# A change to a kernel

A Trainium2 kernel in raw Bass. Each change is traced through the code before it is run; then its result is given, and at the end why.

## The inputs

From the reference program:

~~~python
D_MODEL = 1024
BATCH = 1
SEQ = 512
DEPTH = 2
HEAD_DIM = 64
ROPE_THETA = 10000.0
NORM_EPS = 1e-6
D_FF = 4 * D_MODEL
Q_BLOCK = 128
A_HEADS = D_MODEL // (2 * HEAD_DIM)
IDX_HEADS = 4
DSA_TOPK = 256
B_HEADS = D_MODEL // (2 * HEAD_DIM)
B_KV_GROUPS = 2
CMP_BLOCK = 32
CMP_STRIDE = 16
CMP_HIDDEN = 256
SLC_BLOCK = 64
SLC_TOPN = 16
WINDOW = 512
C_HEADS = D_MODEL // (2 * HEAD_DIM)
EVEN_SPLITS = (A_HEADS * HEAD_DIM, HEAD_DIM, HEAD_DIM, IDX_HEADS * HEAD_DIM, HEAD_DIM, IDX_HEADS, B_HEADS * HEAD_DIM, 6 * B_KV_GROUPS * HEAD_DIM, 3 * B_HEADS)
EVEN_IN = sum(EVEN_SPLITS)
EVEN_MIX = (A_HEADS + B_HEADS) * HEAD_DIM
ODD_MIX = C_HEADS * 2 * HEAD_DIM
ODD_IN = 3 * ODD_MIX
DEPTH_2 = 1
GRID_W = 64
N_META = 16
EPS = 1e-6
NA_HEADS = 8
NA_HEAD_DIM = 64
NA_WIDTH = NA_HEADS * NA_HEAD_DIM
NA_WIN_H = 8
NA_WIN_W = 16
HG_HEADS = 4
HG_DK = 128
HG_DV = 128
HG_KDIM = HG_HEADS * HG_DK
HG_VDIM = HG_HEADS * HG_DV
HG_CHUNK = 16
D_FF_2 = 4 * D_MODEL
IN_COLS = sum(IN_SPLIT)
def setup_inputs(seed=0):
    out = dict(first_inputs(seed))
    for name, value in second_inputs(seed + 1).items():
        if name != "x":
            out[name + "_2"] = value
    return out
def setup_inputs(seed=0):
    import zlib
    import numpy as np
    out = dict(_drawn_inputs(seed))
    spreads = {}
    factors = {'even_cmp_pe': 7.324,
     'odd_lambda': 8.0,
     'hg_norm_2': 3.653,
     'na_rpb_2': 8.0,
     'hg_lb_logits_2': 5.391}
    for name, (base, spread) in spreads.items():
        noise = np.random.default_rng([zlib.crc32(name.encode()), seed]).standard_normal(out[name].shape)
        drawn = base * np.exp(spread * noise) if base else spread * noise
        out[name] = jnp.asarray(drawn.astype(out[name].dtype))
    for name, factor in factors.items():
        out[name] = (out[name] * factor).astype(out[name].dtype)
    return out
~~~

## The kernel

This version passes the check below. Parts that the changes do not touch are left out, as marked.

~~~python
import math
from contextlib import ExitStack
import numpy as np
import concourse.bass as bass
from concourse import mybir
F32 = mybir.dt.float32
BF16 = mybir.dt.bfloat16
U8 = mybir.dt.uint8
R32 = mybir.dt.float32r
ALU = mybir.AluOpType
ACT = mybir.ActivationFunctionType
AX = mybir.AxisListType
T = 512
D = 1024
NT = 4
KT = 8
META = 16
# ... lines 18 to 53 left out
        same = (q[:, None] // (2 * m)) == (q[None, :] // (2 * m))
# ... lines 55 to 65 left out
class Signal:
# ... lines 67 to 69 left out
    def next(self, *names):
        self.n += self.by
        for name in names:
            assert Signal.counting or self.n <= self.values[name], name
            if Signal.counting:
                self.values[name] = self.n
        return self.sem, self.by
    def at(self, name):
        return self.sem, 1 if Signal.counting else self.values[name]
    def now(self, back=0):
        return self.sem, max(self.n - back * self.by, 1)
# ... lines 81 to 86 left out
def run(*programs):
    for p in programs:
        for _ in p:
            pass
def beside(main, other, n):
    for _ in main:
        for _ in range(n):
            next(other, None)
        yield
    for _ in other:
        yield
def build(nc, ins, out):
    ctx = ExitStack()
    with ctx:
        def sb(name, shape, dt=F32):
            return ctx.enter_context(nc.sbuf_tensor(name, shape, dt))[tuple(slice(None) for _ in shape)]
# ... lines 103 to 107 left out
        banks = ctx.enter_context(nc.psum_tensor("banks", [128, 8, 512], F32))[:, :, :]
        bank = [banks[:, i, :] for i in range(8)]
        h = sb("h", [128, NT, D])
        rows = sb("rows", [NROWS, 128])
        ident = sb("k_c_ident", [128, 128])
# ... lines 113 to 122 left out
        WL = [sb(f"wl{i}", [128, 2048], R32) for i in range(2)]
        ARENA = 17920
        arena_at = nc.sbuf_base
        big = sb("big", [128, ARENA])
        hTr = nc.alloc_sbuf_tensor_at("hTr", [128, 16384], R32, offset=arena_at)[:, :]
        cols = sb("cols", [128, 128])
# ... lines 129 to 136 stand in the diff
        cosT = sb("k_c_cos", [128, T])
        sinT = sb("k_c_sin", [128, T])
        rotm = sb("k_c_rot", [128, 128])
# ... lines 140 to 143 left out
        winm = sb("k_c_win", [128, 64])
        lb = sb("lb", [128, 2, 2, 4])
        xs = [big[:, ARENA - (i + 1) * D:ARENA - i * D] for i in range(NT)]
        def region(at, shape):
            n = int(np.prod(shape[1:]))
            assert at + n <= ARENA, (at, shape)
            v = big[0:shape[0], at:at + n]
            return v.rearrange("p (a b) -> p a b", b=shape[2]) if len(shape) == 3 else v
        def regions(at, *shapes):
            views = []
            for shape in shapes:
                views.append(region(at, shape))
                at += int(np.prod(shape[1:]))
            return views, at
# ... lines 158 to 165 left out
        win_in, zero_in, pad_in = signal("win_in", 16), signal("zero_in", 16), signal("pad_in", 16)
        bias_in = [signal(f"bias_in{i}", 16) for i in range(2)]
        hgain_in, stored = signal("hgain_in", 16), signal("stored", 16)
        p_mm, p_turn, p_rot = signal("p_mm"), signal("p_turn"), signal("p_rot")
        p_score, p_flip, p_out, p_cmp, p_hg = [signal(n) for n in ("p_score", "p_flip", "p_out", "p_cmp", "p_hg")]
        a_hi, a_sq, a_part, a_keep, a_rope = [signal(n) for n in ("a_hi", "a_sq", "a_part", "a_keep", "a_rope")]
        a_up, a_exp, a_flip, a_misc, a_hg = [signal(n) for n in ("a_up", "a_exp", "a_flip", "a_misc", "a_hg")]
        v_lo, v_add, v_part, v_keep, v_rope = [signal(n) for n in ("v_lo", "v_add", "v_part", "v_keep", "v_rope")]
        v_norm, v_up, v_max, v_prob, v_top = [signal(n) for n in ("v_norm", "v_up", "v_max", "v_prob", "v_top")]
        v_misc, v_hg = signal("v_misc"), signal("v_hg")
        g_pow, g_cos, g_up, g_misc, g_hg = [signal(n) for n in ("g_pow", "g_cos", "g_up", "g_misc", "g_hg")]
# ... lines 177 to 185 left out
        def tm_piece(key, name, k0, c0, raw=False):
# ... lines 187 to 191 left out
        for k0 in (0, 4):
# ... lines 193 to 206 left out
        for c in range(2):
            src = ins["even_w_out"][:, c * 512:(c + 1) * 512]
# ... lines 209 to 253 left out
        def take(pe, key):
            kts, ncols, _, raw = SPEC[key]
            if Signal.counting:
                ORDER.append(key)
                if not raw:
                    SPLITS.append(key)
            if raw:
                pe.wait_ge(*piece_in[ORDER.index(key) % 2].at(key))
                return stage_of(key).rearrange("p (k n) -> p k n", n=ncols)
            pe.wait_ge(*v_lo.at(key))
            return [x.rearrange("p (k n) -> p k n", n=ncols) for x in halves_of(key)]
        at_split = {}
        def split(e, key, ahead=1):
# ... lines 267 to 284 left out
        engine = {}
# ... lines 286 to 297 left out
        def products(pe, outp, pairs, start, stop):
            n = len(pairs)
            for k, (lh, ll, rh, rl) in enumerate(pairs):
                for m, (x, y) in enumerate(((lh, rh), (lh, rl), (ll, rh))):
                    t = pe.matmul(outp, x, y, start=(start and k == 0 and m == 0), stop=(stop and k == n - 1 and m == 2))
            return t
        def tokens(k, t0, n):
            if t0 == T:
                return uMh[:, k, 0:n], uMl[:, k, 0:n]
            return uTh[:, k, t0:t0 + n], uTl[:, k, t0:t0 + n]
        def fm(pe, outp, w, c0, tag, n0=0, n=T):
            wh, wl = w
            for k in range(KT):
                if tag is not None:
                    pe.wait_ge(*v_part.at((tag, k)))
                t = products(pe, outp, [(wh[:, k, c0:c0 + 128], wl[:, k, c0:c0 + 128], *tokens(k, n0, n))],
                             k == 0, k == KT - 1)
            return t
        def tm(pe, outp, w, t0, part, ncols, k0):
            wh, wl = w
            return products(pe, outp, [(*tokens(k0 + k, t0, part), wh[:, k, 0:ncols], wl[:, k, 0:ncols])
                                       for k in range(4)], k0 == 0, k0 == 4)
# ... lines 320 to 336 left out
        def act_norm(act, tag, gname, g0):
            act.wait_ge(*v_misc.at("cols"))
            for k in range(KT):
                act.wait_ge(*p_turn.at((tag, k)))
                act.activation(uTh[:, k, 0:T], bank[k], ACT.Copy, scale=col(gname, g0 + k)).then_inc(*a_part.next((tag, k)))
            yield
# ... lines 343 to 374 left out
        def pool_norm(pool, tag, twice=False):
            for i in range(NT):
                pool.wait_ge(*v_norm.at((tag, "ms", i)))
                pool.tensor_tensor(nrm[:, i, 5:6], nrm[:, i, 4:5], half[:, 0:1], ALU.pow).then_inc(*g_pow.next((tag, i)))
                if twice:
                    pool.wait_ge(*v_norm.at((tag, "ms2", i)))
                    pool.tensor_tensor(nrm[:, i, 8:9], nrm[:, i, 7:8], half[:, 0:1], ALU.pow).then_inc(
                        *g_pow.next((tag, "2", i)))
            yield
        def pe_add(pe, tag, lhs, nk, ready, free, banks=range(8)):
# ... lines 385 to 400 left out
        def act_add(act, tag, nk, norm=None, gain=False, scratch=None):
# ... lines 402 to 415 left out
        def dve_add(dve, tag, nk, norm=None, gain=False, banks=range(8)):
# ... lines 417 to 494 left out
                def free(pe, c, i):
                    if q < 3:
                        pe.wait_ge(*a_up.at((tag, "relu", q + 1, c * 4 + i)))
                    else:
                        pe.wait_ge(*v_add.at(((tag, "down", 2), c, i)))
# ... lines 500 to 517 left out
        def pool_mlp(pool, tag):
            for q in range(4):
                yield from pool_up(pool, tag, q)
# ... lines 521 to 603 left out
        (qaT, kaT, va, qiT, kiT, qbT, kcT, ksT, vsb, kwT, vcT, vw), at = regions(
            0, [128, 4, T], [128, T], [128, 4, 64], [128, 2, T], [128, T], [128, 4, T], [128, T], [128, T],
            [128, 4, 128], [128, T], [128, T], [128, 4, 128])
# ... lines 607 to 610 left out
        (X_0, X_1, cH, cG, w2s, kcc, vcc), _ = regions(X0, [128, 2, T], [128, 2, T], [128, 4, 62], [128, 4, 62],
                                                      [128, 4, 64], [128, 32], [128, 8, 64])
        X = (X_0, X_1)
# ... lines 614 to 1131 left out
            def free(pe, c, i):
                if c:
                    pe.wait_ge(*v_part.at(("dsa", 3)))
                elif i == 0:
                    pe.wait_ge(*v_rope.at("qa3"))
                else:
                    pe.wait_ge(*a_exp.at(("even", N_UNITS - 1 if i == 3 else N_UNITS - 2, 1)))
            return pe_add(pe, ("out0",), lhs, 8, ready, free, OUT0_BANKS)
        (QT, KTt, V, OQ, lm, lamb, lv, subg, PD0, PD1, PD2, TD0, TD1), _ = regions(
            0, [128, 8, T], [128, 8, T], [128, 4, D], [128, 2, T], [128, 128], [128, 256], [128, 4], [128, 1],
            [128, 528], [128, 528], [128, 528], [128, 528], [128, 528])
# ... lines 1143 to 1223 left out
            dve.tensor_tensor(uMl, meta_y, uMh.bitcast(F32), ALU.subtract).then_inc(*v_part.next("meta"))
# ... lines 1225 to 1350 left out
        def dve_diff_max(dve, n):
            hh, i = DIFF[n]
            for c in range(2):
                dve.wait_ge(*p_score.at(("diff", n, c)))
                dve.tensor_reduce(small[n % 16][:, c:c + 1], diff_bank(n, c)[:, 0:(i + 1) * 128], AX.X, ALU.max,
                                  negate=True).then_inc(*v_max.next(("diff", n, c)))
        def act_diff_exp(act, n):
            hh, i = DIFF[n]
            w, m = (i + 1) * 128, small[n % 16]
            for c in range(2):
# ... lines 1361 to 1366 left out
                act.activation(diff_p(n, c)[:, 0:w], diff_bank(n, c)[:, 0:w], ACT.Exp, bias=m[:, c:c + 1],
                               accum_out=m[:, 2 + c:3 + c]).then_inc(*a_exp.next(("diff", n, c)))
# ... lines 1369 to 1457 left out
        def pe_diff(pe):
            N = len(DIFF)
# ... lines 1460 to 1475 left out
        def act_diff(act):
            N = len(DIFF)
# ... lines 1478 to 1493 left out
        def dve_diff(dve):
            N = len(DIFF)
# ... lines 1496 to 1521 left out
        def pe_out1(pe):
# ... lines 1523 to 1526 left out
            def free(pe, c, i):
                if c:
                    pe.wait_ge(*v_part.at(("rows", 7)))
                elif i < 2:
                    pe.wait_ge(*v_rope.at("dq7"))
                else:
                    pe.wait_ge(*a_exp.at(("diff", 31, 1)))
            return pe_add(pe, ("out1",), lhs, 8, ready, free, OUT1_BANKS)
        (nq, nk, nv, nbr), at = regions(0, [128, 4, T], [128, 4, T + META], [128, 4, T], [128, 2, 896])
        HG0 = 2048
        HG1 = max(at, HG0 + 7040)
        (hv, hsg, hq, nvm, hvm, ST, oh), _ = regions(
            HG1, [128, 4, T], [128, 4, T], [128, 4, T], [META, T], [META, T], [128, 8, 128], [128, 4, 128])
        onT, ohT = nq, hq
        pad = nc.dram_tensor("pad", (8, 15, 128), F32, kind="Internal").ap()
        def pe_nq(pe):
            for f in range(4):
                if f % 2 == 0:
                    w = take(pe, ("nq", f // 2))
                t = fm(pe, bank[f % 4], w, f % 2 * 128, "n4" if f == 0 else None)
                t.then_inc(*p_mm.next(("nq", f), *([("free", ("nq", f // 2))] if f % 2 else [])))
                yield
        def dve_nq(dve):
            for f in range(4):
                if f % 2 == 0:
                    split("dve", ("nq", f // 2))
                    dve.wait_ge(*p_mm.at(("nq", f)))
                    dve.tensor_scalar(nq[:, f, :], bank[f][:, ::-1], 0.125, None, ALU.mult).then_inc(*v_keep.next(("nq", f)))
                yield
        def act_nq(act):
            for f in range(4):
                if f % 2 == 0:
                    split("act", ("nq", f // 2))
                else:
                    act.wait_ge(*p_mm.at(("nq", f)))
                    act.activation(nq[:, f, :], bank[f][:, ::-1], ACT.Copy, scale=0.125).then_inc(*a_keep.next(("nq", f)))
                yield
        def kept(f, name):
            return (a_keep if f % 2 else v_keep).at((name, f))
        def pe_nk(pe):
            for f in range(4):
                if f % 2 == 0:
                    w = take(pe, ("nk", f // 2))
                pe.wait_ge(*kept(f, "nq"))
                fm(pe, bank[f], w, f % 2 * 128, None).then_inc(*p_mm.next(("nk", f)))
                t = fm(pe, bank[4 + f][:, 0:META], w, f % 2 * 128, None, T, META)
                t.then_inc(*p_mm.next(("nk", f, "meta"), *([("free", ("nk", f // 2))] if f % 2 else [])))
                yield
        def dve_nk(dve):
            for f in range(4):
                if f % 2 == 0:
                    split("dve", ("nk", f // 2))
                    dve.wait_ge(*p_mm.at(("nk", f, "meta")))
                    dve.tensor_copy(nk[:, f, 0:T], bank[f])
                    dve.tensor_copy(nk[:, f, T:T + META], bank[4 + f][:, 0:META]).then_inc(*v_keep.next(("nk", f)))
                yield
        def act_nk(act):
            for f in range(4):
                if f % 2 == 0:
                    split("act", ("nk", f // 2))
                else:
                    act.wait_ge(*p_mm.at(("nk", f, "meta")))
# ... lines 1589 to 1635 stand in the diff
            pool.dma_start(pad.rearrange("h a b -> (h a) b"), ins["c_zero"]).then_inc(*zero_in.next("zero"))
            pool.wait_ge(*zero_in.at("zero"))
# ... lines 1638 to 1767 stand in the diff
            sets = []
            for d in range(2):
                views, at = regions(at, *[[128, T if c == 1 or (c == 0 and d) else T + META] for c in range(3)])
                sets.append(views)
            FQK.append(sets)
        assert at <= HG1
# ... lines 1774 to 1777 left out
        def dve_bounds(dve):
            dve.tensor_tensor(lb[:, :, 0, :], lg[:, :, 1, :], lg[:, :, 0, :], ALU.subtract)
            dve.tensor_tensor(lb[:, :, 1, :], lg[:, :, 0, :], lg[:, :, 1, :], ALU.subtract).then_inc(*v_hg.next("lb0"))
            dve.wait_ge(*a_hg.at("lb"))
            dve.tensor_scalar(lb, lb, 1.0, None, ALU.add).then_inc(*v_hg.next("lb1"))
            dve.wait_ge(*v_hg.now())
            dve.reciprocal(lb, lb).then_inc(*v_hg.next("lb"))
            yield
        def act_bounds(act):
# ... lines 1787 to 1854 stand in the diff
        def pe_z_free(pe, hd, x):
            n = 4 * hd + x - 2
            if n < 0:
                pe.wait_ge(*v_hg.at(("hq", 3)))
            elif n % 4 == 3:
                pe.wait_ge(*v_hg.at((n // 4, "diag")))
            else:
                pe.wait_ge(*a_hg.at((n // 4, "k", n % 4)))
        def pe_gates(pe, hd):
            wh, wl = take(pe, ("z", hd))
# ... lines 1865 to 1889 left out
        def act_gates(act, hd):
            split("act", ("z", hd))
            for x, (d, c0, n) in enumerate(GATES):
                F_, Q_, K_ = FQK[hd % 2][d]
# ... lines 1894 to 1913 left out
        def dve_gates(dve, hd):
            split("dve", ("z", hd))
            for x, (d, c0, n) in enumerate(GATES):
                F_, Q_, K_ = FQK[hd % 2][d]
# ... lines 1918 to 1936 left out
        def pool_gates(pool, hd):
            for x in range(3):
# ... lines 1939 to 1943 left out
                if x == 2:
                    F_, Q_, K_ = FQK[hd % 2][0]
# ... lines 1946 to 1958 left out
        def pe_levels(pe, hd):
            for li in range(7):
                for d in range(2):
                    F_, Q_, K_ = FQK[hd % 2][d]
# ... lines 1963 to 1993 left out
        def pool_levels(pool, hd):
            for li in range(7):
                for d in range(2):
# ... lines 1997 to 2002 left out
                    qv = pairs(Q_, T, m)[:, :, qs, :]
# ... lines 2004 to 2132 left out
            dve.tensor_tensor(oh, oh, r.unsqueeze(2).to_broadcast([128, 4, 128]), ALU.mult).then_inc(*v_hg.next((hd, "on")))
# ... lines 2134 to 2253 left out
        def pe_out2(pe):
            def ready(pe, g):
                pe.wait_ge(*v_part.at(("mix", g * 4 + 3)))
            def free(pe, c, i):
                pe.wait_ge(*v_part.at(("mix", 3)))
# ... lines 2259 to 2297 left out
        def pe_program(pe):
            pe.wait_ge(*rows_in.at("rows"))
            pe.wait_ge(*ident_in.at("ident"))
            pe.transpose(bank[7][:, 0:NROWS], rows[:, :], ident[0:NROWS, 0:NROWS]).then_inc(*p_turn.next("cols"))
# ... lines 2302 to 2309 left out
            for x in range(3):
                pe_er(pe, *divmod(2 + x, 3))
            run(pe_compressed(pe), pe_even(pe))
            run(pe_norm(pe, "n1"), pe_mlp(pe, "mlp0", "n1"))
# ... lines 2314 to 2320 stand in the diff
        def act_program(act):
            engine["act"], at_split["act"] = act, 0
            run(act_squares(act, "n0"))
            split("act", ORDER[0], 0)
            run(act_norm(act, "n0", "mix_norm_g", 0), act_rope(act, r_index))
# ... lines 2326 to 2331 left out
            act_er(act, 1)
            run(act_even(act), act_add(act, ("out0",), 8, "n1", False, (P[3], P[4])))
            run(act_norm(act, "n1", "mlp_norm_g", 0), act_mlp(act, "mlp0", "n2"))
# ... lines 2335 to 2342 stand in the diff
            run(act_norm(act, "n5", "norm_mlp_2", 0), act_mlp(act, "mlp2", "final"))
        def dve_program(dve):
# ... lines 2345 to 2356 left out
            split("dve", ("w1", 1, 1))
            dve_gelu(dve)
            run(dve_compressed(dve), dve_even(dve), dve_add(dve, ("out0",), 8, "n1", False, OUT0_BANKS))
            run(dve_norm(dve, "n1", "mlp_norm_g", 0), dve_mlp(dve, "mlp0", "n2"))
            run(dve_norm(dve, "n2", "mix_norm_g", 8), dve_meta(dve), dve_values(dve), dve_lambda(dve))
# ... lines 2362 to 2369 stand in the diff
            run(dve_norm(dve, "n5", "norm_mlp_2", 0), dve_mlp(dve, "mlp2", "final"), dve_final(dve))
        def pool_program(pool):
            pool.dma_start(big[:, X0 + 1792:X0 + 1920], ins["c_causal"]).then_inc(*masks_in.next("masks"))
            pool.dma_start(big[:, X0 + 1920:X0 + 2048], ins["c_cmp"]).then_inc(*masks_in.next("masks"))
            pool.wait_ge(*v_misc.at("half"))
            run(pool_norm(pool, "n0"))
            pool.wait_ge(*masks_in.at("masks"))
            pool.wait_ge(*ident_in.at("ident"))
            pool.tensor_copy(causal, big[:, X0 + 1792:X0 + 1920])
            pool.tensor_copy(cmpm, big[:, X0 + 1920:X0 + 2048])
            pool.tensor_copy(identb, ident).then_inc(*g_misc.next("masks"))
            pool.wait_ge(*piece_in[1].at(ORDER[1]))
            pool.dma_start(big[:, X0:X0 + 1792], ins["c_lev"]).then_inc(*lev_in.next("lev"))
            pool.wait_ge(*lev_in.at("lev"))
            pool.tensor_copy(lev, big[:, X0:X0 + 1792]).then_inc(*g_misc.next("lev"))
# ... lines 2385 to 2390 left out
            run(pool_norm(pool, "n1"), pool_mlp(pool, "mlp0"), pool_norm(pool, "n2"), pool_lambda(pool))
            run(pool_meta(pool), pool_diff(pool))
# ... lines 2393 to 2400 stand in the diff
            pool.wait_ge(*p_turn.at(("n5", 7)))
            pool.dma_start(fgain, bass.AP(ins["norm_final_2"].tensor, 0, [[0, 128], [1, D]])).then_inc(*gain_in.next("final"))
            run(pool_mlp(pool, "mlp2"), pool_norm(pool, "final"))
# ... lines 2404 to 2428 left out
def kernel(**inputs):
# ... lines 2430 to 2435 left out
    for n, a in arrays.items():
        ins[n] = nc.dram_tensor(n, a.shape, mybir.dt.from_np(a.dtype), kind="ExternalInput").ap()
# ... lines 2438 to 2448 left out
~~~

## The check

Each version is built for the chip and then run in the instruction-level simulator with its race detector on. The run must end, and the outputs must be finite and agree with the reference within bounds. A version can fail by a data race, a semaphore race, a deadlock, NaN or inf, wrong values, a read of memory that it has not written, or a refusal by the build. The simulator fills memory that was never written with NaN and refuses most reads of bytes that still belong to an earlier tile.

## Change 1, to the kernel above

~~~diff
--- before.py
+++ after.py
@@ -129,8 +129,10 @@
         lev = sb("lev", [128, 14 * 128], U8)
         nrm = sb("nrm", [128, NT, 16])
         small = [sb(f"sm{i}", [128, 16]) for i in range(16)]
-        P = [sb(f"p{i}", [128, 528]) for i in range(5)]
-        TT = [sb(f"t{i}", [128, 528]) for i in range(4)]
+        PP = sb("p", [128, 5, 528])
+        TP = sb("t", [128, 4, 528])
+        P = [PP[:, i, :] for i in range(5)]
+        TT = [TP[:, i, :] for i in range(4)]
         q_at = nc.sbuf_base
         Q = [sb(f"q{i}", [128, D]) for i in range(2)]
         Qr = nc.alloc_sbuf_tensor_at("qr", [128, 2 * D], R32, offset=q_at)[:, :]
@@ -1589,47 +1591,36 @@
                     act.activation(nk[:, f, 0:T], bank[f], ACT.Copy)
                     act.activation(nk[:, f, T:T + META], bank[4 + f][:, 0:META], ACT.Copy).then_inc(*a_keep.next(("nk", f)))
                 yield
-        TOK_BANKS = {"nv": (0, 1, 2, 3, 4), "hv": (5, 6, 7, 0, 1), "hg": (2, 3, 4, 5)}
-        def pe_tok(pe, tag, free):
-            bks = TOK_BANKS[tag]
+        def pe_nv(pe):
             for k0 in (0, 4):
-                w = take(pe, (tag, k0))
-                for i, b in enumerate(bks):
+                w = take(pe, ("nv", k0))
+                for i in range(NT + 1):
+                    part = 128 if i < NT else META
                     if k0 == 0:
-                        free(pe, i)
-                    part = 128 if i < NT else META
-                    t = tm(pe, bank[b][0:part, :], w, i * 128, part, 512, k0)
-                    names = [(tag, i)] if k0 else []
-                    if i == len(bks) - 1:
-                        names.append(("free", (tag, k0)))
+                        pe.wait_ge(*kept(i % 4, "nk"))
+                    t = tm(pe, bank[i][0:part, :], w, i * 128, part, 512, k0)
+                    names = [("nv", i)] if k0 else []
+                    if i == NT:
+                        names.append(("free", ("nv", k0)))
                     if names:
                         t.then_inc(*p_mm.next(*names))
             yield
-        def pe_nv(pe):
-            def free(pe, i):
-                pe.wait_ge(*kept(i if i < 4 else 0, "nk"))
-            return pe_tok(pe, "nv", free)
-        def keep_bank(tag, i):
-            dest, meta = {"nv": (nv, nvm), "hv": (hv, hvm)}[tag]
-            b = bank[TOK_BANKS[tag][i]]
-            return (dest[:, i, :], b) if i < NT else (meta, b[0:META, :])
-        def act_tok(act, tag):
+        def act_nv(act):
             for k0 in (0, 4):
-                split("act", (tag, k0))
+                split("act", ("nv", k0))
             for i in (1, 3):
-                dest, b = keep_bank(tag, i)
-                act.wait_ge(*p_mm.at((tag, i)))
-                act.activation(dest, b, ACT.Copy).then_inc(*a_keep.next((tag, i)))
-            yield
-        def dve_tok(dve, tag):
+                act.wait_ge(*p_mm.at(("nv", i)))
+                act.activation(nv[:, i, :], bank[i], ACT.Copy).then_inc(*a_keep.next(("nv", i)))
+            yield
+        def dve_nv(dve):
             for k0 in (0, 4):
-                split("dve", (tag, k0))
+                split("dve", ("nv", k0))
             for i in (0, 2, 4):
-                dest, b = keep_bank(tag, i)
-                dve.wait_ge(*p_mm.at((tag, i)))
-                dve.tensor_copy(dest, b).then_inc(*v_keep.next((tag, i)))
-            yield
-        NB = [nbr[:, i, :] for i in range(2)]
+                dve.wait_ge(*p_mm.at(("nv", i)))
+                dve.tensor_copy(nv[:, i, :] if i < NT else nvm, bank[i] if i < NT else bank[i][0:META, :]).then_inc(
+                    *v_keep.next(("nv", i)))
+            yield
+        NB = [nbr[:, 0, :], nbr[:, 1, :], Q[1][:, 0:896], big[:, 8000:8896]]
         def pool_pad(pool):
             pool.wait_ge(*p_turn.at(("n4", 7)))
             pool.dma_start(winm, ins["c_win"]).then_inc(*win_in.next("win"))
@@ -1638,130 +1629,214 @@
             pool.dma_start(pad[:, :, 48:79], ins["na_rpb_2"].rearrange("o h a b -> (o h) a b")).then_inc(*pad_in.next("pad"))
             pool.wait_ge(*pad_in.at("pad"))
             yield
-        def pool_bias(pool):
-            for hh in range(8):
-                b = NB[hh % 2]
-                if hh >= 2:
-                    pool.wait_ge(*v_max.at(("na", (hh - 2) * 4 + 3, "s")))
-                for e2 in range(2):
-                    src = bass.AP(pad.tensor, hh * 15 * 128 + e2 * 128, [[1, 64], [128, 14], [1, 64]])
-                    pool.dma_start(b[e2 * 64:(e2 + 1) * 64, :].rearrange("p (a b) -> p a b", b=64), src).then_inc(
-                        *bias_in[hh % 2].next(("bias", hh)))
-                if hh == 0:
-                    pool.wait_ge(*win_in.at("win"))
-                pool.wait_ge(*bias_in[hh % 2].at(("bias", hh)))
-                bv = b.rearrange("p (a b) -> p a b", b=64)
-                pool.tensor_tensor(bv, bv, winm.unsqueeze(1).to_broadcast([128, 14, 64]), ALU.add).then_inc(
-                    *g_misc.next(("bias", hh)))
-                yield
-        NA = [(hh, i) for hh in range(8) for i in range(NT)]
-        def na_p(n):
-            return P[n % 5]
-        def na_rows(hh):
-            return slice((hh % 2) * 64, (hh % 2) * 64 + 64)
+        def pool_bias(pool, hh):
+            b = NB[hh % 4]
+            if hh >= 4:
+                pool.wait_ge(*v_max.at(("na", (hh // 2 - 2) * 4 + 3, "s")))
+            elif hh == 2:
+                pool.wait_ge(*v_norm.at(("n4", 3)))
+            for e2 in range(2):
+                src = bass.AP(pad.tensor, hh * 15 * 128 + e2 * 128, [[1, 64], [128, 14], [1, 64]])
+                pool.dma_start(b[e2 * 64:(e2 + 1) * 64, :].rearrange("p (a b) -> p a b", b=64), src).then_inc(
+                    *bias_in[hh % 2].next(("bias", hh)))
+            if hh == 0:
+                pool.wait_ge(*win_in.at("win"))
+            pool.wait_ge(*bias_in[hh % 2].at(("bias", hh)))
+            bv = b.rearrange("p (a b) -> p a b", b=64)
+            pool.tensor_tensor(bv, bv, winm.unsqueeze(1).to_broadcast([128, 14, 64]), ALU.add).then_inc(
+                *g_misc.next(("bias", hh)))
+        NA = [(f, i) for f in range(4) for i in range(NT)]
+        JOBS = [("hq", f) for f in range(4)] + [("hv", i) for i in range(NT + 1)] + [("hg", i) for i in range(NT)]
+        NA_STEPS = len(NA) + 2
+        JOBS_AT = [[] for _ in range(NA_STEPS)]
+        for x in range(2 * len(JOBS)):
+            JOBS_AT[x * (NA_STEPS - 1) // (2 * len(JOBS))].append(divmod(x, 2))
+        job_w = {}
+        def job_bank(jb):
+            kind, x = JOBS[jb]
+            return bank[6 + jb % 2][0:META, :] if x == NT else bank[6 + jb % 2]
+        def job_kept(jb):
+            return (a_keep if jb % 2 else v_keep).at(("job", jb))
+        def pe_job(pe, jb, hf):
+            kind, x = JOBS[jb]
+            if hf == 0:
+                pe.wait_ge(*(job_kept(jb - 2) if jb >= 2 else kept(2 + jb, "nk")))
+            names = [("job", jb)] if hf else []
+            if kind == "hq":
+                if hf == 0 and x % 2 == 0:
+                    job_w[kind] = take(pe, (kind, x // 2))
+                wh, wl = job_w[kind]
+                s = slice(x % 2 * 128, (x % 2 + 1) * 128)
+                t = products(pe, job_bank(jb), [(wh[:, k, s], wl[:, k, s], *tokens(k, 0, T))
+                                                for k in range(hf * 4, hf * 4 + 4)], hf == 0, hf == 1)
+                if hf and x % 2:
+                    names.append(("free", (kind, x // 2)))
+            else:
+                if x == 0:
+                    job_w[kind, hf] = take(pe, (kind, hf * 4))
+                t = tm(pe, job_bank(jb), job_w[kind, hf], x * 128, 128 if x < NT else META, 512, hf * 4)
+                if jb + 1 == len(JOBS) or JOBS[jb + 1][0] != kind:
+                    names.append(("free", (kind, hf * 4)))
+            if names:
+                t.then_inc(*p_mm.next(*names))
+        def job_dest(jb):
+            kind, x = JOBS[jb]
+            return hvm if x == NT else {"hq": hq, "hv": hv, "hg": hsg}[kind][:, x, :]
+        def act_job(act, jb):
+            if jb % 2:
+                act.wait_ge(*p_mm.at(("job", jb)))
+                act.activation(job_dest(jb), job_bank(jb), ACT.Copy).then_inc(*a_keep.next(("job", jb)))
+        def dve_job(dve, jb):
+            if jb % 2 == 0:
+                dve.wait_ge(*p_mm.at(("job", jb)))
+                dve.tensor_copy(job_dest(jb), job_bank(jb)).then_inc(*v_keep.next(("job", jb)))
+        def jobs_done(n):
+            return [jb for jb, hf in JOBS_AT[n - 1] if hf] if 0 < n <= NA_STEPS else []
+        def split_jobs(name, n):
+            for jb, hf in JOBS_AT[n] if n < NA_STEPS else ():
+                kind, x = JOBS[jb]
+                if kind == "hq" and hf == 0 and x % 2 == 0:
+                    split(name, (kind, x // 2))
+                elif kind != "hq" and x == 0:
+                    split(name, (kind, hf * 4))
+        def na_pair(n):
+            return PP[:, 2 * (n % 2):2 * (n % 2) + 2, :]
+        def na_turned(n):
+            return TP[:, 2 * (n % 2):2 * (n % 2) + 2, 0:T]
+        def na_meta(n):
+            return P[4][0:META, (n % 2) * 256:(n % 2 + 1) * 256]
+        NA_META = bank[2][:, 0:2 * META]
+        NA_META_T = bank[2][0:META, 256:512]
         def pe_na_scores(pe, n):
-            hh, i = NA[n]
-            p, f = na_rows(hh), hh // 2
-            qv = nq[p, f, T - (i + 1) * 128:T - i * 128]
-            b0, b1 = bank[2 * n % 4], bank[(2 * n + 1) % 4]
+            f, i = NA[n]
             if n == 0:
-                for x in range(4):
+                for x in range(3):
                     pe.wait_ge(*kept(x, "nv"))
-                pe.wait_ge(*v_keep.at(("nv", 4)))
-            if n >= 2:
-                pe.wait_ge(*v_max.at(("na", n - 2, "s")))
-            pe.matmul(b0, qv, nk[p, f, 0:T], start=True, stop=True)
-            pe.matmul(b1[:, 0:META], qv, nk[p, f, T:T + META], start=True, stop=True).then_inc(*p_score.next(("na", n)))
+            else:
+                pe.wait_ge(*v_max.at(("na", n - 1, "s")))
+            qv = [nq[g * 64:(g + 1) * 64, f, T - (i + 1) * 128:T - i * 128] for g in range(2)]
+            for g in range(2):
+                pe.matmul(bank[g], qv[g], nk[g * 64:(g + 1) * 64, f, 0:T], start=True, stop=True)
+            for g in range(2):
+                t = pe.matmul(NA_META[:, g * META:(g + 1) * META], qv[g], nk[g * 64:(g + 1) * 64, f, T:T + META],
+                              start=True, stop=True)
+            t.then_inc(*p_score.next(("na", n)))
         def dve_na_max(dve, n):
-            hh, i = NA[n]
-            q, m = na_p(n), small[n % 16]
+            f, i = NA[n]
+            q, m = na_pair(n), small[n % 16]
             o = (6 - 2 * i) * 64
             dve.wait_ge(*p_score.at(("na", n)))
             if i == 0:
-                dve.wait_ge(*g_misc.at(("bias", hh)))
-            if n >= 5:
-                dve.wait_ge(*p_flip.at(("na", n - 5)))
-            dve.tensor_tensor(q[:, 0:T], bank[2 * n % 4], NB[hh % 2][:, o:o + T], ALU.add)
-            dve.tensor_copy(q[:, T:T + META], bank[(2 * n + 1) % 4][:, 0:META]).then_inc(*v_max.next(("na", n, "s")))
+                dve.wait_ge(*g_misc.at(("bias", 2 * f + 1)))
+            if n >= 2:
+                dve.wait_ge(*p_flip.at(("na", n - 2)))
+            for g in range(2):
+                dve.tensor_tensor(q[:, g, 0:T], bank[g], NB[(2 * f + g) % 4][:, o:o + T], ALU.add)
+            dve.tensor_copy(q[:, :, T:T + META], NA_META.rearrange("p (g n) -> p g n", g=2)).then_inc(
+                *v_max.next(("na", n, "s")))
             dve.wait_ge(*v_max.now())
-            dve.tensor_reduce(m[:, 0:1], q, AX.X, ALU.max, negate=True).then_inc(*v_max.next(("na", n)))
+            dve.tensor_reduce(m[:, 0:2], q, AX.X, ALU.max, negate=True).then_inc(*v_max.next(("na", n)))
         def act_na_exp(act, n):
-            q, m = na_p(n), small[n % 16]
+            q, m = na_pair(n), small[n % 16]
             act.wait_ge(*v_max.at(("na", n)))
-            act.activation(q, q, ACT.Exp, bias=m[:, 0:1], accum_out=m[:, 1:2]).then_inc(*a_exp.next(("na", n)))
+            for g in range(2):
+                act.activation(q[:, g, :], q[:, g, :], ACT.Exp, bias=m[:, g:g + 1], accum_out=m[:, 2 + g:3 + g]).then_inc(
+                    *a_exp.next(("na", n, g)))
         def dve_na_prob(dve, n):
-            q, m = na_p(n), small[n % 16]
-            dve.wait_ge(*a_exp.at(("na", n)))
-            dve.reciprocal(m[:, 2:3], m[:, 1:2]).then_inc(*v_prob.next(("na", n, "r")))
+            q, m = na_pair(n), small[n % 16]
+            dve.wait_ge(*a_exp.at(("na", n, 1)))
+            dve.reciprocal(m[:, 4:6], m[:, 2:4]).then_inc(*v_prob.next(("na", n, "r")))
             dve.wait_ge(*v_prob.now())
-            dve.tensor_scalar(q, q, m[:, 2:3], None, ALU.mult).then_inc(*v_prob.next(("na", n)))
+            for g in range(2):
+                t = dve.tensor_scalar(q[:, g, :], q[:, g, :], m[:, 4 + g:5 + g], None, ALU.mult)
+            t.then_inc(*v_prob.next(("na", n)))
         def pe_na_flip(pe, n):
-            q = na_p(n)
+            q = na_pair(n)
             pe.wait_ge(*v_prob.at(("na", n)))
-            if n >= 1:
+            if n:
                 pe.wait_ge(*a_flip.at(("na", n - 1)))
                 pe.wait_ge(*v_misc.at(("na", n - 1)))
-            for k in range(4):
-                pe.transpose(bank[4][:, k * 128:(k + 1) * 128], q[:, k * 128:(k + 1) * 128], ident)
-            pe.transpose(bank[5][0:META, 0:128], q[:, T:T + META], ident).then_inc(*p_flip.next(("na", n)))
+            else:
+                pe.wait_ge(*kept(3, "nv"))
+                pe.wait_ge(*v_keep.at(("nv", 4)))
+            for g in range(2):
+                for k in range(4):
+                    s = slice(k * 128, (k + 1) * 128)
+                    pe.transpose(bank[3 + g][:, s], q[:, g, s], ident)
+            for g in range(2):
+                t = pe.transpose(NA_META_T[:, g * 128:(g + 1) * 128], q[:, g, T:T + META], ident)
+            t.then_inc(*p_flip.next(("na", n)))
         def act_na_flip(act, n):
             act.wait_ge(*p_flip.at(("na", n)))
             if n >= 2:
                 act.wait_ge(*p_out.at(("na", n - 2)))
-            act.activation(TT[2 * n % 4][:, 0:T], bank[4], ACT.Copy).then_inc(*a_flip.next(("na", n)))
+            act.activation(na_turned(n), banks[:, 3:5, :], ACT.Copy).then_inc(*a_flip.next(("na", n)))
         def dve_na_flip(dve, n):
             dve.wait_ge(*p_flip.at(("na", n)))
             if n >= 2:
                 dve.wait_ge(*p_out.at(("na", n - 2)))
-            dve.tensor_copy(TT[(2 * n + 1) % 4][0:META, 0:128], bank[5][0:META, 0:128]).then_inc(*v_misc.next(("na", n)))
+            dve.tensor_copy(na_meta(n), NA_META_T).then_inc(*v_misc.next(("na", n)))
         def pe_na_out(pe, n):
-            hh, i = NA[n]
-            f = hh // 2
-            o = bank[6 + f % 2][na_rows(hh), T - (i + 1) * 128:T - i * 128]
+            f, i = NA[n]
             pe.wait_ge(*a_flip.at(("na", n)))
             pe.wait_ge(*v_misc.at(("na", n)))
-            if f >= 2 and n % 8 == 0:
-                pe.wait_ge(*a_keep.at(("on", f - 2)))
+            if i == 0:
+                pe.wait_ge(*(a_keep.at(("on", f - 1)) if f else kept(1, "nk")))
+            o = [bank[5][g * 64:(g + 1) * 64, T - (i + 1) * 128:T - i * 128] for g in range(2)]
             for k in range(4):
-                pe.matmul(o, nv[:, k, hh * 64:hh * 64 + 64], TT[2 * n % 4][:, k * 128:(k + 1) * 128],
-                          start=(k == 0), stop=False)
-            t = pe.matmul(o, nvm[:, hh * 64:hh * 64 + 64], TT[(2 * n + 1) % 4][0:META, 0:128], start=False, stop=True)
+                for g in range(2):
+                    hh = 2 * f + g
+                    pe.matmul(o[g], nv[:, k, hh * 64:hh * 64 + 64], na_turned(n)[:, g, k * 128:(k + 1) * 128],
+                              start=(k == 0), stop=False)
+            for g in range(2):
+                hh = 2 * f + g
+                t = pe.matmul(o[g], nvm[:, hh * 64:hh * 64 + 64], na_meta(n)[:, g * 128:(g + 1) * 128], start=False, stop=True)
             t.then_inc(*p_out.next(("na", n)))
         def act_na_out(act, n):
-            hh, i = NA[n]
-            if n % 8 == 7:
-                f = hh // 2
+            f, i = NA[n]
+            if i == 3:
                 act.wait_ge(*p_out.at(("na", n)))
-                act.activation(onT[:, f, :], bank[6 + f % 2][:, ::-1], ACT.Copy).then_inc(*a_keep.next(("on", f)))
+                act.activation(onT[:, f, :], bank[5][:, ::-1], ACT.Copy).then_inc(*a_keep.next(("on", f)))
         def pe_na(pe):
             N = len(NA)
-            for n in range(N + 6):
-                if n >= 6:
-                    pe_na_out(pe, n - 6)
-                if 0 <= n - 4 < N:
-                    pe_na_flip(pe, n - 4)
+            for n in range(NA_STEPS):
+                jobs = list(JOBS_AT[n])
+                if jobs:
+                    pe_job(pe, *jobs.pop(0))
+                if n >= 2:
+                    pe_na_out(pe, n - 2)
+                for jb, hf in jobs:
+                    pe_job(pe, jb, hf)
+                if 0 <= n - 1 < N:
+                    pe_na_flip(pe, n - 1)
                 if n < N:
                     pe_na_scores(pe, n)
                 yield
         def act_na(act):
             N = len(NA)
-            for n in range(N + 6):
-                if n >= 6:
-                    act_na_out(act, n - 6)
-                if 0 <= n - 4 < N:
-                    act_na_flip(act, n - 4)
+            for n in range(NA_STEPS + 1):
+                for jb in jobs_done(n):
+                    act_job(act, jb)
                 if 0 <= n - 1 < N:
                     act_na_exp(act, n - 1)
+                if 0 <= n - 2 < N:
+                    act_na_out(act, n - 2)
+                split_jobs("act", n)
+                if 0 <= n - 1 < N:
+                    act_na_flip(act, n - 1)
                 yield
         def dve_na(dve):
             N = len(NA)
-            for n in range(N + 6):
-                if 0 <= n - 4 < N:
-                    dve_na_flip(dve, n - 4)
-                if 0 <= n - 3 < N:
-                    dve_na_prob(dve, n - 3)
+            for n in range(NA_STEPS + 1):
                 if 0 <= n - 1 < N:
                     dve_na_max(dve, n - 1)
+                for jb in jobs_done(n):
+                    dve_job(dve, jb)
+                if 0 <= n - 1 < N:
+                    dve_na_prob(dve, n - 1)
+                split_jobs("dve", n)
+                if 0 <= n - 1 < N:
+                    dve_na_flip(dve, n - 1)
                 yield
         FQK, at = [], HG0
         for s in range(2):
@@ -1787,68 +1862,39 @@
             act.wait_ge(*v_hg.at("lb0"))
             act.activation(lb, lb, ACT.Exp).then_inc(*a_hg.next("lb"))
             yield
-        def pe_hv(pe):
-            def free(pe, i):
-                if i == 0:
-                    pe.wait_ge(*a_keep.at(("on", 3)))
-            return pe_tok(pe, "hv", free)
-        def pe_hg(pe):
-            return pe_tok(pe, "hg", lambda pe, i: pe.wait_ge(*v_keep.at(("hv", 0))) if i == 3 else None)
         hgain = Q[0][:, 0:T]
         def pool_gain(pool):
             pool.wait_ge(*a_hg.at("lb"))
             pool.dma_start(hgain, bass.AP(ins["hg_norm_2"].tensor, 0, [[0, 128], [1, T]])).then_inc(*hgain_in.next("hgain"))
             yield
+        def act_silu(act):
+            for f in range(4):
+                act.wait_ge(*job_kept(f))
+                act.wait_ge(*p_flip.at(("na", 15)))
+                act.activation(P[f][:, 0:T], hq[:, f, :], ACT.Sigmoid).then_inc(*a_hg.next(("hq", f)))
+            yield
+        def dve_silu(dve):
+            for f in range(4):
+                dve.wait_ge(*a_hg.at(("hq", f)))
+                dve.tensor_tensor(hq[:, f, :], P[f][:, 0:T], hq[:, f, :], ALU.mult).then_inc(*v_hg.next(("hq", f)))
+            yield
         def act_gain(act):
-            for k0 in (0, 4):
-                split("act", ("hg", k0))
             for i in range(NT):
-                act.wait_ge(*p_mm.at(("hg", i)))
-                act.activation(P[i][:, 0:T], bank[TOK_BANKS["hg"][i]], ACT.Sigmoid).then_inc(*a_hg.next(("hg", i)))
+                act.wait_ge(*job_kept(9 + i))
+                act.wait_ge(*p_out.at(("na", 15)))
+                act.activation(TT[i][:, 0:T], hsg[:, i, :], ACT.Sigmoid).then_inc(*a_hg.next(("hg", i)))
             yield
         def dve_gain(dve):
-            for k0 in (0, 4):
-                split("dve", ("hg", k0))
             for i in range(NT):
                 dve.wait_ge(*a_hg.at(("hg", i)))
-                dve.tensor_tensor(P[i][:, 0:T], P[i][:, 0:T], bank[TOK_BANKS["hg"][i]], ALU.mult).then_inc(
-                    *v_hg.next(("silu", i)))
+                dve.tensor_tensor(hsg[:, i, :], TT[i][:, 0:T], hsg[:, i, :], ALU.mult).then_inc(*v_hg.next(("silu", i)))
             yield
         def pool_silu_gain(pool):
             pool.wait_ge(*hgain_in.at("hgain"))
             for i in range(NT):
                 pool.wait_ge(*v_hg.at(("silu", i)))
-                pool.tensor_tensor(hsg[:, i, :], P[i][:, 0:T], hgain, ALU.mult).then_inc(*g_hg.next(("hsg", i)))
-            yield
-        HQ_P = (4, 0, 1, 2)
-        def pe_hq(pe):
-            for f in range(4):
-                if f % 2 == 0:
-                    w = take(pe, ("hq", f // 2))
-                if f == 0:
-                    pe.wait_ge(*kept(3, "hv"))
-                    pe.wait_ge(*v_keep.at(("hv", 4)))
-                if f == 2:
-                    pe.wait_ge(*v_hg.at(("silu", 1)))
-                t = fm(pe, bank[f], w, f % 2 * 128, None)
-                t.then_inc(*p_mm.next(("hq", f), *([("free", ("hq", f // 2))] if f % 2 else [])))
-                yield
-        def act_hq(act):
-            for f in range(4):
-                if f % 2 == 0:
-                    split("act", ("hq", f // 2))
-                act.wait_ge(*p_mm.at(("hq", f)))
-                if f:
-                    act.wait_ge(*g_hg.at(("hsg", f - 1)))
-                act.activation(P[HQ_P[f]][:, 0:T], bank[f], ACT.Sigmoid).then_inc(*a_hg.next(("hq", f)))
-                yield
-        def dve_hq(dve):
-            for f in range(4):
-                if f % 2 == 0:
-                    split("dve", ("hq", f // 2))
-                dve.wait_ge(*a_hg.at(("hq", f)))
-                dve.tensor_tensor(hq[:, f, :], P[HQ_P[f]][:, 0:T], bank[f], ALU.mult).then_inc(*v_hg.next(("hq", f)))
-                yield
+                pool.tensor_tensor(hsg[:, i, :], hsg[:, i, :], hgain, ALU.mult).then_inc(*g_hg.next(("hsg", i)))
+            yield
         GATES = ((0, 0, T), (0, T, META), (1, 0, T))
         def z_bank(hd, x):
             return bank[(4 * hd + x) % 2]
@@ -2314,7 +2360,6 @@
             run(pe_norm(pe, "n2"), pe_values(pe), pe_meta_columns(pe), pe_diff(pe))
             run(pe_norm(pe, "n3"), pe_mlp(pe, "mlp1", "n3"))
             run(pe_norm(pe, "n4"), pe_nq(pe), pe_nk(pe), pe_nv(pe), pe_na(pe))
-            run(pe_hv(pe), pe_hg(pe), pe_hq(pe))
             run(heads_of(lambda hd: pe_gates(pe, hd), lambda hd: pe_levels(pe, hd), lambda hd: pe_rest(pe, hd)))
             run(beside(pe_mixing(pe, 0), pe_rest(pe, 3), 2), pe_mixing(pe, 1), pe_out2(pe))
             run(pe_norm(pe, "n5"), pe_mlp(pe, "mlp2", "n5"))
@@ -2335,8 +2380,8 @@
             run(act_norm(act, "n2", "mix_norm_g", 8), act_meta(act), act_values(act), act_lambda(act), act_meta_columns(act))
             run(act_diff(act), act_add(act, ("out1",), 8, "n3"))
             run(act_norm(act, "n3", "mlp_norm_g", 8), act_mlp(act, "mlp1", "n4", True))
-            run(act_norm(act, "n4", "norm_mix_2", 0), act_nq(act), act_nk(act), act_tok(act, "nv"), act_na(act))
-            run(act_bounds(act), act_tok(act, "hv"), act_gain(act), act_hq(act))
+            run(act_norm(act, "n4", "norm_mix_2", 0), act_nq(act), act_nk(act), act_nv(act), act_bounds(act), act_na(act))
+            run(act_silu(act), act_gain(act))
             run(heads_of(lambda hd: act_gates(act, hd), lambda hd: iter(range(14)), lambda hd: act_rest(act, hd)))
             run(beside(act_mixing(act, 0), act_rest(act, 3), 2), act_mixing(act, 1), act_mixed(act))
             run(act_add(act, ("out2",), 8, "n5"))
@@ -2362,8 +2407,8 @@
             run(dve_meta_columns(dve), dve_meta_rest(dve))
             run(dve_diff(dve), dve_add(dve, ("out1",), 8, "n3", False, OUT1_BANKS))
             run(dve_norm(dve, "n3", "mlp_norm_g", 8), dve_mlp(dve, "mlp1", "n4", True))
-            run(dve_norm_twice(dve, "n4", "norm_mix_2", 0), dve_nq(dve), dve_nk(dve), dve_tok(dve, "nv"), dve_na(dve))
-            run(dve_bounds(dve), dve_tok(dve, "hv"), dve_gain(dve), dve_hq(dve))
+            run(dve_norm_twice(dve, "n4", "norm_mix_2", 0), dve_nq(dve), dve_nk(dve), dve_nv(dve), dve_bounds(dve), dve_na(dve))
+            run(dve_silu(dve), dve_gain(dve))
             run(heads_of(lambda hd: dve_gates(dve, hd), lambda hd: dve_levels(dve, hd), lambda hd: dve_rest(dve, hd)))
             run(beside(dve_mixing(dve, 0), dve_rest(dve, 3), 2), dve_mixing(dve, 1), dve_mixed(dve))
             run(dve_add(dve, ("out2",), 8, "n5"))
@@ -2393,8 +2438,12 @@
             run(pool_norm(pool, "n3"))
             pool.wait_ge(*p_turn.at(("n3", 7)))
             pool.dma_start(fgain, bass.AP(ins["final_norm_g"].tensor, 0, [[0, 128], [1, D]])).then_inc(*gain_in.next("fg"))
-            run(pool_mlp(pool, "mlp1"), pool_norm(pool, "n4", True), pool_pad(pool), pool_bias(pool))
-            run(pool_gain(pool), pool_silu_gain(pool))
+            run(pool_mlp(pool, "mlp1"), pool_norm(pool, "n4", True), pool_pad(pool))
+            for hh in range(8):
+                pool_bias(pool, hh)
+                if hh == 1:
+                    run(pool_gain(pool))
+            run(pool_silu_gain(pool))
             run(heads_of(lambda hd: pool_gates(pool, hd), lambda hd: pool_levels(pool, hd), lambda hd: pool_rest(pool, hd)))
             run(pool_rest(pool, 3), pool_mixing(pool))
             run(pool_norm(pool, "n5"))
~~~

### Trace

1. The diff, hunk by hunk.
 - P and TT become slices of `PP` [128,5,528] and `TP` [128,4,528].
 - `pe_tok`, `act_tok` and `dve_tok` shrink to nv-only forms. `NB` grows to four bias buffers, adding `Q[1][:, 0:896]` and `big[:, 8000:8896]`.
 - `pool_bias` becomes one call per head. Neighbourhood attention handles two heads per step: scores in banks 0 and 1, `NA_META` and `NA_META_T` in bank 2, flips in banks 3 and 4, outputs in bank 5.
 - hq, hv and hg become 13 jobs in banks 6 and 7, spread over 18 steps by `JOBS_AT`. Silu and gain move to SBUF copies.
 - `pe_hv`, `pe_hg` and `pe_hq` go. `act_bounds` and `dve_bounds` move before na. The Pool program calls `pool_gain` after head 1.

2. Space. nq ends at 2048, nk at 4160, nv at 6208 and nbr at 8000. HG1 = max(8000, 9088) = 9088. NB[3] spans 8000 to 8896, so it stays below hv. The SBUF tensors keep their sizes. This closes.

3. Do the new bias buffers overwrite live data? NB[2] and NB[3] are first written after `v_norm.at(("n4", 3))`, on top of the earlier `p_turn` wait. For hh=4 the wait is on `("na", 3, "s")`, the last reader of NB[0] in pair 0; hh=7 waits for n=7, the last reader of NB[3] in pair 1. `dve_na_max` at i=0 waits for `("bias", 2f+1)`, a Pool count that includes both heads. This closes, apart from uses of Q[1] in unprinted lines.

4. Pair buffers. `na_pair(n)` alternates P[0:2] and P[2:4], and DVE waits for `p_flip` n-2 before rewriting. `na_turned` and `na_meta` alternate by n%2 and wait for `p_out` n-2. `m` uses columns 0-1, 2-3 and 4-5. P columns 0 to 527 are all written before exp: 512 by the adds and 16 by the copy. No unwritten read appears.

5. Bank 5 accumulation. Head g writes partitions 64g to 64g+63, so the two interleaved groups occupy different quadrants. The Trainium skill's PSUM page puts the zero region at bank × quadrant, so g=1's start leaves g=0's bits alone. Each i finishes before the next starts. The bank is reused only after `("on", f-1)`. This closes.

6. Jobs. x*17//26 gives steps 0,0,1,1,2,3,3,4,5,5,6,7,7,8,9,9,10,…,15,16. Job jb waits for job jb-2's copy. Job 2 begins in PE step 2, while job 0 ends in step 0 and is copied in consumer step 1. Later starts also leave two steps. Jobs 0 and 1 wait for the nk copies of banks 6 and 7. Bank reuse closes.

7. Is bank 2 ordered between PE and DVE? PE step n issues flip n-1, whose last writes go to `NA_META_T = bank[2][0:META, 256:512]`, with `p_flip`. It then issues `pe_na_scores(n)`, which writes `NA_META = bank[2][:, 0:2 * META]` on all 128 partitions.
 The scores wait only on `v_max.at(("na", n - 1, "s"))`. That covers DVE's read of `NA_META` for n-1.
 DVE's read of `NA_META_T` is `dve.tensor_copy(na_meta(n), NA_META_T)`, after `p_flip` and marked by `v_misc`.

8. For n=1: PE finishes flip 0 and `p_flip` rises. DVE may begin copying bank 2, partitions 0-15. PE proceeds through the score matmuls to banks 0 and 1, then writes bank 2, partitions 0-127. Does any wait put `v_misc ("na",0)` before those writes? `v_misc` for n-1 is awaited in `pe_na_out(n-1)` (PE step n+1) and in `pe_na_flip(n)` (also step n+1), both after scores n. The `v_max` count for n-1 "s" precedes the flip copy on DVE. So nothing orders the copy against the scores.

9. Does it matter that columns 0-31 and 256-511 are disjoint? The PSUM page states that a TensorE write and a VectorE read on one bank × quadrant collide even at disjoint columns, and that nothing in the hardware arbitrates. Quadrant 0 is shared. The two score matmuls first cover some of the time, but a duration is not an order. In steps with splits, DVE runs `split_jobs` before `dve_na_flip`, so the copy can start late. The pair stays unordered for n=1 to 15.

10. Can weight splitting stall? In step 5 the PE's first job is job 4, hf 0, and it takes `("hv", 0)`, waiting for `v_lo`. ACT step 5 calls `act_na_out(3)` before `split_jobs("act", 5)`, and that waits for `p_out` 3, issued by PE after the first job. If hv0 were split only there, the engines would wait in a circle. The default `ahead=1` suggests that an earlier call splits it. With that reading, `split(("hv", 4))` in step 5 would also want ("hg", 0), while `("free", ("hv", 0))` comes only with job 8, hf 0, in PE step 10. WL has two buffers. The body of `split` is left out, so a hang is a suspicion only, and it would come after n=1.

11. After na. `pe_z_free` waits for `v_hg ("hq", 3)`. This follows DVE's last reads of banks 0, 1, 2 and 6 in program order, and ACT's reads of banks 3, 4, 5 and 7 through `a_hg`. `dve_gain` now comes after hq, so TT is still being read when the gates start. Whether the gates write TT is in left-out lines.

12. Weighing. The unordered bank 2 pair follows from printed lines, holds on every schedule and appears already at n=1. The possible hang in the splits needs unseen lines and sits at step 5. The forecast is a race reported as a PSUM bank conflict between PE's meta scores and DVE's copy of the turned meta probabilities.

Verdict before the run: it fails with a data race (chance of passing: 22 in 100).

### Result

The version failed with a data race.

~~~text
PsumBankConflict: PSUM bank conflict (core 0): PE WRITE(banks) and the earlier PE WRITE(banks) both use PSUM bank 2, partitions 0-31, and nothing orders them: the earlier instruction is PE instruction #6315 and engine PE is only synchronized with PE instructions through #6264. PSUM collision: two Tensor Engine matmuls from different row tiles (stationary operands at SBUF partitions 0 and 64, tiling mode 64x128) write the same PSUM bank quadrant (partitions 0-127 and 0-127) without ordering. The PE array runs different row tiles of one tiling mode concurrently; on trn2 this is NRT error 1004 (PSUM_COLLISION) at 4 or more fp32 columns per matmul and silently wrong sums at 1-2 columns.
Prior Instruction I-10886 :  PE Matmult out=[dt.float32@banks_set+1024:[[4096, 128], [1, 16]]] in=[dt.float32@big_set+2560:[[17920, 64], [1, 16]], dt.float32@big_set+384:[[17920, 64], [1, 128]]] start_tensor_calc=True stop_tensor_calc=True tile_size=(64, 128) tile_position=(0, 0) 
Current Instruction I-10887 :  PE Matmult out=[dt.float32@banks_set+1040:[[4096, 128], [1, 16]]] in=[dt.float32@big_set+1149440:[[17920, 64], [1, 16]], dt.float32@big_set+1147264:[[17920, 64], [1, 128]]] start_tensor_calc=True stop_tensor_calc=True tile_size=(64, 128) tile_position=(64, 0)  update:S[p_score]++1
~~~

## Trying a fix

At n=0 the prior and current PE instructions are the two meta score matmuls. Outputs +1024 and +1040, 16 columns each, are both in bank 2. Operands at 2560 and 384 start at partition 0; 1149440 and 1147264 add 64*17920, so partition 64. The new g loop writes both heads to `NA_META` with one increment after both, so the two row tiles are unordered. Banks 0, 1 and 3 to 7 are taken, so a PE wait on head 0's completion is to separate them; the full-bank scores already have a bank each. Bank 2 also needs the wait missing in trace steps 7 to 9. Likely, by step 10, `split` of ("hv", 4) also looks ahead to ("hg", 0) before ("hv", 0) is free; ("hg", 4) repeats this. Second halves should not look ahead.

~~~diff
--- before.py
+++ after.py
@@ -1699,5 +1699,5 @@
                     split(name, (kind, x // 2))
                 elif kind != "hq" and x == 0:
-                    split(name, (kind, hf * 4))
+                    split(name, (kind, hf * 4), 1 - hf)
         def na_pair(n):
             return PP[:, 2 * (n % 2):2 * (n % 2) + 2, :]
@@ -1718,8 +1718,12 @@
             for g in range(2):
                 pe.matmul(bank[g], qv[g], nk[g * 64:(g + 1) * 64, f, 0:T], start=True, stop=True)
+            if n:
+                pe.wait_ge(*v_misc.at(("na", n - 1)))
             for g in range(2):
+                if g:
+                    pe.wait_ge(*p_score.now())
                 t = pe.matmul(NA_META[:, g * META:(g + 1) * META], qv[g], nk[g * 64:(g + 1) * 64, f, T:T + META],
                               start=True, stop=True)
-            t.then_inc(*p_score.next(("na", n)))
+                t.then_inc(*p_score.next(("na", n) if g else ("na", n, "meta0")))
         def dve_na_max(dve, n):
             f, i = NA[n]
~~~

Head 1's meta matmul now follows head 0's completion, and bank 2 is rewritten only after DVE's turned copy. That copy's own waits are for flip n-1 and output n-3, both issued before scores n, so the new wait likely closes no circle. The first-half calls still split both halves, ("hg", 4) after job 8 frees ("hv", 4) in step 11. The risks are the hidden body of `split` and TT or Q uses in left-out lines, so passing is somewhat likelier than not. Chance of passing: 60 in 100.

The patched version passed the check.

The run confirms that the patched version passes; it was not run on a chip. The patch cures the fault: `pe.wait_ge(*p_score.now())` orders the two row tiles. It gives up the overlap of the two meta matmuls, and of both with DVE's turned copy. Both overlaps are ones that the bank rules forbid. The wait for `("na", n - 1)` in `v_misc` in `pe_na_flip` is redundant. The `1 - hf` hunk guesses at the left-out `split`, and no run tested it alone.

## Why change 1 failed

The deciding rule is in the message and in the Trainium skill's PSUM page: two TensorE writes from different row tiles of one tiling mode may not be in one bank × quadrant together, and disjoint columns do not help. Queue order is not enough between them.

The passing kernel had one head per n, with `bank[2 * n % 4]` and `bank[(2 * n + 1) % 4]`, and waited for `("na", n - 2, "s")` before reuse. Score matmuls of two heads therefore never met in a bank without a wait between them.

The trace in hindsight. The forecast was right, by a wrong cause. Steps 7 to 9 decided it, and they examined only PE against DVE in bank 2; the two meta matmuls were never compared with each other.

Step 12 is false: "reported as a PSUM bank conflict between PE's meta scores and DVE's copy". The report names two PE matmuls, at n=0, before the n=1 of step 12.

The pair in steps 8 and 9 follows from the printed lines, but no run reported it: the failing run stopped before it. In the patched version meta score n first waits for `v_misc` of n-1, which orders the pair.

Step 10 rests on the left-out body of `split` and stays open, since the patched version changed those calls as well. Step 11's TT doubt and step 3's Q[1] rested on left-out lines too; the pass reported no fault in either.

To carry over. When matmuls take operands from only part of the partitions, as two heads of 64 do, check for each pair with no wait between them whether the stationary operands lie in different row tiles of one tiling mode while the outputs share a PSUM bank and quadrant. Disjoint columns and queue order do not separate them.
